# A change to a kernel

A Trainium2 kernel in Tile. Each change is traced through the code before it is run; then its result is given, and at the end why.

## The inputs

From the reference program:

~~~python
D_MODEL = 1024
BATCH = 1
SEQ = 1024
DEPTH = 2
HEAD_DIM = 64
A_Q_HEADS = 8
A_KV_HEADS = 2
WINDOW = 128
ROPE_DIM = HEAD_DIM // 4
ROPE_THETA = 500000.0
B_HEADS = 4
B_DK = 64
B_DV = 64
C_HEADS = 4
C_DK = 64
C_DV = 64
CONV_WIDTH = 4
CHUNK = 64
D_FF = -(-8 * D_MODEL // (3 * 256)) * 256
D_MIX = A_Q_HEADS * HEAD_DIM + B_HEADS * B_DV + C_HEADS * C_DV
C_CONV_CH = C_HEADS * (2 * C_DK + C_DV)
IN_SIZES = (A_Q_HEADS * HEAD_DIM, A_KV_HEADS * HEAD_DIM, A_KV_HEADS * HEAD_DIM,
            B_HEADS * B_DK, B_HEADS * B_DK, B_HEADS * B_DV, B_HEADS * B_DV,
            C_CONV_CH, C_HEADS * C_DV, C_HEADS, C_HEADS)
D_IN = sum(IN_SIZES)
NORM_EPS = 1e-6
kernel_name = 'hybrid_swa_hgrn2_gdn_block'
_drawn_inputs = setup_inputs
def setup_inputs(seed: int = 0) -> dict:
    key = jax.random.key(seed)
    ks = jax.random.split(key, 24)
    f32 = jnp.float32
    def nrm(k, shape, scale):
        return jax.random.normal(k, shape, f32) * scale
    x = nrm(ks[0], (BATCH, SEQ, D_MODEL), 1.0)
    c = nrm(ks[1], (BATCH, D_MODEL), 1.0)
    positions = jnp.broadcast_to(jnp.arange(SEQ, dtype=jnp.int32)[None, :], (BATCH, SEQ))
    ada_w = nrm(ks[2], (DEPTH, D_MODEL, 6 * D_MODEL), 0.5 * D_MODEL ** -0.5)
    ada_b = nrm(ks[3], (DEPTH, 6 * D_MODEL), 0.02)
    norm_mix = 1.0 + nrm(ks[4], (DEPTH, D_MODEL), 0.05)
    w_in = nrm(ks[5], (DEPTH, D_MODEL, D_IN), D_MODEL ** -0.5)
    attn_q_norm = 1.0 + nrm(ks[6], (DEPTH, HEAD_DIM), 0.05)
    attn_k_norm = 1.0 + nrm(ks[7], (DEPTH, HEAD_DIM), 0.05)
    attn_sinks = nrm(ks[8], (DEPTH, A_Q_HEADS), 1.0)
    hgrn_lb_logits = nrm(ks[9], (DEPTH, B_HEADS * B_DK), 1.0)
    hgrn_out_norm = 1.0 + nrm(ks[10], (DEPTH, B_DV), 0.05)
    gdn_conv_w = nrm(ks[11], (DEPTH, CONV_WIDTH, C_CONV_CH), CONV_WIDTH ** -0.5)
    gdn_a_log = jnp.log(jax.random.uniform(ks[12], (DEPTH, C_HEADS), f32, 1.0, 16.0))
    dt = jnp.exp(jax.random.uniform(ks[13], (DEPTH, C_HEADS), f32, math.log(1e-3), math.log(1e-1)))
    gdn_dt_bias = dt + jnp.log(-jnp.expm1(-dt))
    gdn_out_norm = 1.0 + nrm(ks[14], (DEPTH, C_DV), 0.05)
    w_out = nrm(ks[15], (DEPTH, D_MIX, D_MODEL), D_MIX ** -0.5)
    norm_ffn = 1.0 + nrm(ks[16], (DEPTH, D_MODEL), 0.05)
    w_gate = nrm(ks[17], (DEPTH, D_MODEL, D_FF), D_MODEL ** -0.5)
    w_up = nrm(ks[18], (DEPTH, D_MODEL, D_FF), D_MODEL ** -0.5)
    w_down = nrm(ks[19], (DEPTH, D_FF, D_MODEL), D_FF ** -0.5)
    return {'x': x, 'c': c, 'positions': positions, 'ada_w': ada_w, 'ada_b': ada_b,
            'norm_mix': norm_mix, 'w_in': w_in, 'attn_q_norm': attn_q_norm,
            'attn_k_norm': attn_k_norm, 'attn_sinks': attn_sinks, 'hgrn_lb_logits': hgrn_lb_logits,
            'hgrn_out_norm': hgrn_out_norm, 'gdn_conv_w': gdn_conv_w, 'gdn_a_log': gdn_a_log,
            'gdn_dt_bias': gdn_dt_bias, 'gdn_out_norm': gdn_out_norm, 'w_out': w_out,
            'norm_ffn': norm_ffn, 'w_gate': w_gate, 'w_up': w_up, 'w_down': w_down}
def setup_inputs(seed=0):
    import zlib
    import numpy as np
    out = dict(_drawn_inputs(seed))
    spreads = {}
    factors = {'norm_mix': 2.692,
     'attn_q_norm': 8.0,
     'attn_k_norm': 8.0,
     'attn_sinks': 64.0,
     'hgrn_out_norm': 6.624,
     'gdn_out_norm': 8.0,
     'norm_ffn': 2.793}
    for name, (base, spread) in spreads.items():
        noise = np.random.default_rng([zlib.crc32(name.encode()), seed]).standard_normal(out[name].shape)
        drawn = base * np.exp(spread * noise) if base else spread * noise
        out[name] = __import__('jax').numpy.asarray(drawn.astype(out[name].dtype))
    for name, factor in factors.items():
        out[name] = (out[name] * factor).astype(out[name].dtype)
    return out
~~~

## The kernel

This version passes the check below. Parts that the changes do not touch are left out, as marked.

~~~python
import math
from contextlib import ExitStack
import concourse.bass as bass
import concourse.tile as tile
from concourse import mybir
from concourse._compat import with_exitstack
from concourse.masks import make_identity
F32 = mybir.dt.float32
F32R = mybir.dt.float32r
I32 = mybir.dt.int32
U8 = mybir.dt.uint8
AF = mybir.ActivationFunctionType
ALU = mybir.AluOpType
AX = mybir.AxisListType
PSUM = bass.MemoryType.PSUM
DRAM = bass.MemoryType.DRAM
D = 1024
S = 1024
DEPTH = 2
DFF = 2816
HT = 512
NB = 4
EPS = 1e-6
INV_FREQ = [1.0, 0.1939227432012558, 0.03760603070259094, 0.007292664609849453,
            0.0014142135623842478, 0.00027424818836152554, 5.3182957344688475e-05,
            1.0313385246263351e-05]
LEVELS = [32, 16, 8, 4, 2, 1]
HALVES = [64] + LEVELS
NL = len(HALVES)
LN_FLOOR = 60
LN_FLOOR_LN = 60 * math.log(2.0)
C_AQ, C_AK, C_CB, C_KK, C_LF, C_BV, C_BG, C_CG = 0, 512, 768, 776, 1032, 1288, 1544, 1800
TMW = 2056
N_A, N_B, N_C = 54, 40, 82
W_AQ, W_AK, W_BQ, W_BF, W_BV, W_BG, W_CQ, W_CG, W_CB = 0, 512, 768, 1024, 1280, 1536, 1792, 2560, 2816
def bc(ap, shape):
    return ap.broadcast_to(tuple(shape))
class K:
    pass
def rsqrt(k, out, in_, n, scale, eps):
    V = k.nc.vector
    sm = k.small
    v = sm.tile([128, 16], F32, name="rs_v", tag="rs")[:, :n]
    y = sm.tile([128, 16], F32, name="rs_y", tag="rs")[:, :n]
    t = sm.tile([128, 16], F32, name="rs_t", tag="rs")[:, :n]
# ... lines 46 to 53 left out
def build_consts(k, positions):
    nc, tc = k.nc, k.tc
    cp = k.const
    G, V = nc.gpsimd, nc.vector
    t1 = k.mp.tile([128, 1024], F32, name="h_ld")
    t2 = k.mp.tile([128, 6, 128], F32, name="cv").rearrange("p a t -> p (a t)")
# ... lines 60 to 68 left out
    k.identr = cp.tile([128, 128], F32R, name="identr")
    V.tensor_copy(k.identr, idt)
    k.ident = k.identr.bitcast(F32)
    k.ones = cp.tile([128, 128], F32, name="ones")
    G.memset(k.ones, 1.0)
    yield
    def sel(ap, pattern, base, cm):
        G.affine_select(out=ap, in_=ap, pattern=pattern, compare_op=ALU.is_ge, fill=0.0,
                        base=base, channel_multiplier=cm)
    G.memset(mc, 1.0)
# ... lines 79 to 86 left out
    k.mc = cp.tile([128, NL + 1, 128], F32R, name="mcr")
    V.tensor_copy(k.mc, mc)
    k.tri = cp.tile([128, 128], F32, name="tri")
    V.tensor_copy(k.tri, mc[:, NL, :])
    G.memset(k.tri[0:64, 64:128], 0.0)
    k.lmask = cp.tile([128, 7, 64], U8, name="lmask")
    k.lmask0 = cp.tile([128, 64], F32, name="lmask0")
# ... lines 94 to 107 left out
    k.cst = cp.tile([128, 128], F32R, name="cst")
    k.cst2 = cp.tile([128, 128], F32R, name="cst2")
# ... lines 110 to 114 left out
    k.incl = cp.tile([128, 64], F32, name="incl")
    k.nstrict = cp.tile([128, 64], F32, name="nstrict")
# ... lines 117 to 125 left out
    k.amask = cp.tile([128, 128], U8, name="amask")
# ... lines 127 to 129 left out
    k.cm = cp.tile([128, 2], F32, name="cm")
# ... lines 131 to 133 left out
    k.ma1 = cp.tile([128, 1], F32, name="ma1")
# ... lines 135 to 141 left out
    k.delta = cp.tile([128, 4, 32], F32, name="delta")
# ... lines 143 to 153 left out
    rem = 2 * math.pi
    parts = []
    for _ in range(4):
        e2 = math.floor(math.log2(rem)) - 7
        v = math.floor(rem / 2.0 ** e2) * 2.0 ** e2
        parts.append(v)
        rem -= v
    parts.append(rem)
    for v in parts:
        V.scalar_tensor_tensor(out=ang, in0=nn, scalar=-v, in1=ang, op0=ALU.mult, op1=ALU.add)
    lim = float.fromhex("0x1.921fb4p+1")
    V.tensor_scalar(out=ang, in0=ang, scalar1=lim, scalar2=-lim, op0=ALU.min, op1=ALU.max)
    k.sin2 = cp.tile([128, 8, 2, 8], F32, name="sin2")
    k.cos2 = cp.tile([128, 8, 2, 8], F32, name="cos2")
# ... lines 168 to 173 left out
    k.kring = cp.tile([128, 4, 2, 128], F32R, name="kring")
    k.vring = cp.tile([128, 2, 128], F32, name="vring")
    k.sB = cp.tile([128, 2, 128], F32, name="sB")
    k.sC = cp.tile([128, 2, 128], F32, name="sC")
def layer_consts(k, l, w):
    nc = k.nc
    V = nc.vector
    lp = k.lconst
    c = K()
    row = lambda ap, n: bass.AP(tensor=ap.tensor, offset=ap.offset, ap=[[0, 128], [1, n]])
    c.gq = lp.tile([128, 2, 64], F32, name="gq")
    nc.sync.dma_start(out=c.gq[:, 0, :], in_=row(w["attn_q_norm"][l], 64))
    nc.sync.dma_start(out=c.gq[:, 1, :], in_=row(w["attn_k_norm"][l], 64))
    c.sink = lp.tile([128, 8], F32, name="sink")
    nc.sync.dma_start(out=c.sink, in_=row(w["attn_sinks"][l], 8))
    c.gbc = lp.tile([128, 2, 64], F32, name="gbc")
    nc.sync.dma_start(out=c.gbc[:, 0, :], in_=row(w["hgrn_out_norm"][l], 64))
    nc.sync.dma_start(out=c.gbc[:, 1, :], in_=row(w["gdn_out_norm"][l], 64))
    nc.gpsimd.tensor_scalar(out=c.gbc, in0=c.gbc, scalar1=0.5, scalar2=None, op0=ALU.mult)
    c.nega = lp.tile([128, 4], F32, name="nega")
    nc.sync.dma_start(out=c.nega, in_=row(w["gdn_a_log"][l], 4))
    nc.scalar.activation(c.nega, c.nega, AF.Exp)
    nc.gpsimd.tensor_scalar(out=c.nega, in0=c.nega, scalar1=-1.0, scalar2=None, op0=ALU.mult)
    c.dt = lp.tile([128, 4], F32, name="dt")
    nc.sync.dma_start(out=c.dt, in_=row(w["gdn_dt_bias"][l], 4))
    c.cw = lp.tile([128, 6, 4], F32, name="cw")
    nc.sync.dma_start(out=c.cw, in_=w["gdn_conv_w"][l])
    c.lb = c.k1 = None
    if l > 0:
        c.lb = lp.tile([128, 256], F32, name="lb")
        c.k1 = lp.tile([128, 256], F32, name="k1")
# ... lines 205 to 208 left out
        V.tensor_tensor(out=mx, in0=e[:, 0, :], in1=e[:, 1, :], op=ALU.max)
        V.tensor_tensor(out=e, in0=e, in1=bc(mx[:, None, :], (128, DEPTH, 256)), op=ALU.subtract)
        nc.scalar.activation(e, e, AF.Exp)
        V.tensor_tensor(out=mx, in0=e[:, 0, :], in1=e[:, 1, :], op=ALU.add)
        V.reciprocal(mx, mx)
        V.tensor_tensor(out=e, in0=e, in1=bc(mx[:, None, :], (128, DEPTH, 256)), op=ALU.mult)
        V.tensor_tensor(out=c.lb, in0=e[:, 0, :], in1=e[:, 1, :], op=ALU.add)
        V.tensor_tensor(out=c.lb, in0=c.lb, in1=e[:, 0, :], op=ALU.subtract)
        V.tensor_scalar(out=c.k1, in0=c.lb, scalar1=-1.0, scalar2=1.0, op0=ALU.mult, op1=ALU.add)
    return c
def attention(k, lc, h, src, r2):
    nc, tc = k.nc, k.tc
    V, A, G, T = nc.vector, nc.scalar, nc.gpsimd, nc.tensor
# ... lines 222 to 224 left out
    qs = mp.tile([128, 4, 2, 64], F32R, name="a_qs")
    qT = mp.tile([128, 4, 128], F32R, name="a_qT")
    ks = mp.tile([128, 2, 2, 2, 64], F32R, name="a_ks")
# ... lines 228 to 231 left out
    sq = mp.tile([128, 10, 64], F32, name="a_sq")
    def load(b):
        at = r2[:, 2560 + 768 * (b % 2):3328 + 768 * (b % 2)]
        nc.sync.dma_start(out=at, in_=tmr[b, :, 0:768])
        return at
    nxt = load(0)
    yield 3.0
    for b in range(NB):
# ... lines 240 to 248 left out
        ss = k.small.tile([128, 10], F32, name="a_ss")
        V.tensor_reduce(out=ss, in_=sq, op=ALU.add, axis=AX.X)
        rs = k.small.tile([128, 10], F32, name="a_rs")
        rsqrt(k, rs, ss, 10, 1.0 / 64, EPS)
        rq = k.small.tile([128, 8], F32, name="a_rq")
# ... lines 254 to 266 left out
        V.tensor_tensor(out=ps_, in0=xr, in1=s16, op=ALU.mult)
        V.tensor_tensor(out=qk[:, :, 0:8], in0=pc[:, :, 0:8], in1=ps_[:, :, 8:16], op=ALU.subtract)
        V.tensor_tensor(out=qk[:, :, 8:16], in0=pc[:, :, 8:16], in1=ps_[:, :, 0:8], op=ALU.add)
        yield 4.0
        A.activation(ks[:, :, 0], bc(qk[:, 8:10, None, :], (128, 2, 2, 64)), AF.Copy)
        for u in range(2):
            V.tensor_tensor(out=ks[:, :, 1, u, :], in0=qk[:, 8:10, :],
                            in1=ks[:, :, 0, u, :].bitcast(F32), op=ALU.subtract)
        def split_q(g):
            A.activation(qs[:, :, 0, :], qk[:, 4 * g:4 * g + 4, :], AF.Copy)
            V.tensor_tensor(out=qs[:, :, 1, :], in0=qk[:, 4 * g:4 * g + 4, :],
                            in1=qs[:, :, 0, :].bitcast(F32), op=ALU.subtract)
        split_q(0)
        yield 2.0
        pk = k.pb.tile([128, 4, 128], F32R, name="pk", tag="b")
# ... lines 282 to 284 left out
        den = k.small.tile([128, 8], F32, name="a_den")
        yield 0.5
        po = k.pb.tile([128, 4, 128], F32, name="po", tag="b")
        for g in range(2):
            pq = k.pb.tile([128, 4, 128], F32R, name="pq", tag="b")
# ... lines 290 to 297 left out
            for j0 in range(0, 4, 2):
                psc = k.pb.tile([128, 2, 2, 128], F32, name="psc", tag="b")
                for jj in range(2):
                    j = j0 + jj
                    for i in range(2):
# ... lines 303 to 305 left out
                        else:
                            T.matmul(psc[:, jj].rearrange("p a b -> p (a b)"), qT[:, j, :],
                                     k.kring[:, 2 * g + i].rearrange("p a b -> p (a b)"),
                                     start=(i == 0), stop=(i == 1))
                if not first:
                    A.activation(sc[:, j0:j0 + 2, :], psc[:, :, 1 - cur, :], AF.Copy)
                V.copy_predicated(sc[:, j0:j0 + 2, :], bc(k.amask[:, None, :], (128, 2, 128)), psc[:, :, cur, :])
            yield 1.5
            mx = k.small.tile([128, 4], F32, name="a_mx")
# ... lines 315 to 317 left out
            nm = k.small.tile([128, 4], F32, name="a_nm")
# ... lines 319 to 323 left out
            es_ = k.small.tile([128, 4], F32, name="a_es")
# ... lines 325 to 331 left out
            pt = k.pb.tile([128, 4, 128], F32, name="pt", tag="b")
# ... lines 333 to 335 left out
            G.affine_select(out=ptc, in_=ptc, pattern=[[0, 4], [1, 128]],
                            compare_op=ALU.is_ge, fill=0.0, base=0, channel_multiplier=-1)
            if not first:
                A.activation(ptp, pt, AF.Copy)
                G.affine_select(out=ptp, in_=ptp, pattern=[[0, 4], [-1, 128]],
# ... lines 341 to 343 left out
            T.matmul(og, k.vring[:, cur, 64 * g:64 * g + 64], ptc.rearrange("p a b -> p (a b)"),
                     start=True, stop=first)
            if not first:
                T.matmul(og, k.vring[:, 1 - cur, 64 * g:64 * g + 64],
                         ptp.rearrange("p a b -> p (a b)"), start=False, stop=True)
            if g == 0:
                yield 0.0
        ot = mp.tile([128, 4, 128], F32, name="a_ot", tag="fo")
# ... lines 352 to 354 left out
class Finish:
    def __init__(self, k, mixr, gate, t0, b, pt, junk, swapped=False):
        self.k, self.mixr, self.t0, self.b, self.pt, self.junk, self.swapped = k, mixr, t0, b, pt, junk, swapped
        self.g4 = gate.rearrange("p (h d) -> p h d", d=64)
        self.sq = k.mp.tile([128, 4, 64], F32, name="f_sq", tag="f1")
        self.ss = k.small.tile([128, 4], F32, name="f_ss")
    def part(self, po, rows=slice(0, 128)):
        nc = self.k.nc
        p4 = po.rearrange("p (h d) -> p h d", d=64)
        for j in range(4):
            nc.scalar.activation(self.junk[rows, j, :], p4[:, j, :], AF.Square, accum_out=self.ss[rows, j:j + 1])
        nc.vector.tensor_tensor(out=self.sq[rows], in0=p4, in1=self.g4[rows], op=ALU.mult)
    def rest(self):
        k = self.k
        nc = k.nc
        r = k.small.tile([128, 4], F32, name="f_r")
        rsqrt(k, r, self.ss, 4, 1.0 / 64, EPS)
        nc.vector.tensor_tensor(out=self.sq, in0=self.sq, in1=bc(r[:, :, None], (128, 4, 64)), op=ALU.mult)
        yield 6.0
        pt = self.pt()
        for p in range(2):
            nc.tensor.transpose(pt[:, p, :], self.sq[:, 2 * p:2 * p + 2, :].rearrange("p a b -> p (a b)"), k.ident)
        ot = k.mp.tile([128, 4, 128], F32, name="f_ot", tag="fo")
        if self.swapped:
# ... lines 379 to 384 left out
def hgrn(k, lc, l, h, src, r2):
    nc, tc = k.nc, k.tc
    V, A, G, T = nc.vector, nc.scalar, nc.gpsimd, nc.tensor
    tmr = src.tm.rearrange("(b p) c -> p b c", p=128)
    mixr = src.mix.rearrange("(a p) t -> p a t", p=128)
    E = r2[:, 0:2048].rearrange("p (a l t) -> p a l t", a=2, l=NL + 1)
# ... lines 391 to 397 left out
    ld = mp.tile([128, 1024], F32, name="h_ld")
    kk, lf, vv, gate = (ld[:, 256 * i:256 * i + 256] for i in range(4))
    def load(b):
        nc.sync.dma_start(out=ld[:, 0:512], in_=tmr[:, b, C_KK:C_KK + 512])
    load(0)
    yield 3.0
    for b in range(NB):
        nc.sync.dma_start(out=ld[:, 512:1024], in_=tmr[:, b, C_BV:C_BV + 512])
        nc.sync.dma_start(out=qT, in_=src.bq.rearrange("(a p) t -> p a t", p=128)[:, :, 128 * b:128 * b + 128])
        lfh = mp.tile([128, 256], F32R, name="h_lfh")
        A.activation(lfh, lf, AF.Copy)
        lfl = mp.tile([128, 256], F32R, name="h_lfl")
        V.tensor_tensor(out=lfl, in0=lf, in1=lfh.bitcast(F32), op=ALU.subtract)
        yield 1.5
        pk = k.pb.tile([128, 2, 128], F32, name="hpk", tag="b")
# ... lines 413 to 415 left out
        for p in range(2):
            for hf in range(2):
                pd = k.pb.tile([128, 512], F32, name="pd", tag="b")
# ... lines 419 to 423 left out
        pe = k.pb.tile([128, 256], F32, name="pe", tag="b")
# ... lines 425 to 438 left out
        for lv in ((0, 1, 2, 3), (4, 5, 6)):
            pl = [k.pb.tile([128, 4, 2, 64], F32, name=f"pl{r}", tag="b") for r in range(2)]
# ... lines 441 to 466 left out
        po = k.pb.tile([128, 256], F32, name="hpo", tag="b")
        pu = k.pb.tile([128, 2, 128], F32, name="hpu", tag="b")
# ... lines 469 to 488 left out
        fin = Finish(k, mixr, gate, 4, b, lambda: k.pb.tile([128, 2, 128], F32, name="hf_pt", tag="b"),
# ... lines 490 to 492 left out
def gdn(k, lc, h, src, r4):
    nc, tc = k.nc, k.tc
    V, A, G, T = nc.vector, nc.scalar, nc.gpsimd, nc.tensor
    tmr = src.tm.rearrange("(b p) c -> p b c", p=128)
    mixr = src.mix.rearrange("(a p) t -> p a t", p=128)
    TT = r4[0][:, 0:512].rearrange("p (h t) -> p h t", h=4)
    CT = r4[0][:, 512:1024].rearrange("p (h t) -> p h t", h=4)
    AD = r4[1].rearrange("p (j c) -> p j c", c=32)
# ... lines 501 to 504 left out
    L = r4[3][:, 768:1024].rearrange("p (h d) -> p h d", h=4)
    RR = k.mp.tile([128, 2, 4, 64], F32, name="g_RR")
# ... lines 507 to 511 left out
    def load(b):
        cv = mp.tile([128, 6, 128], F32, name="cv")
        nc.sync.dma_start(out=cv, in_=src.cv.rearrange("(a p) t -> p a t", p=128)[:, :, 128 * b:128 * b + 128])
        return cv
    cb = mp.tile([128, NB, 8], F32, name="cb")
    nc.sync.dma_start(out=cb, in_=tmr[:, :, C_CB:C_CB + 8])
    be = mp.tile([128, NB, 4], F32, name="be")
    bh = mp.tile([128, NB, 4], F32, name="bh")
    gg = mp.tile([128, NB, 4], F32, name="gg")
    t1 = mp.tile([128, NB, 4], F32, name="gt1")
# ... lines 522 to 532 left out
    gm = mp.tile([128, NB, 2, 4], F32, name="gm")
# ... lines 534 to 537 left out
    pg = k.pc.tile([128, 64], F32, name="pg", tag="c")
# ... lines 539 to 542 left out
    eg = mp.tile([128, 2, NB, 4], F32, name="eg")
    A.activation(eg.rearrange("p a b h -> p (a b h)"), pg[:, 0:32], AF.Exp)
    gl = mp.tile([128, NB, 2, 2], F32, name="gl")
# ... lines 546 to 548 left out
    ggh = mp.tile([128, NB, 4], F32R, name="ggh")
    V.tensor_copy(ggh, gg)
    ggl = mp.tile([128, NB, 4], F32R, name="ggl")
    V.tensor_tensor(out=ggl, in0=gg, in1=ggh.bitcast(F32), op=ALU.subtract)
    yield 1.0
    hm = lambda hh: (hh % 2) * 2 + hh // 2
    fl = lambda ap: ap.rearrange("p a b -> p (a b)")
    for b in range(NB):
        for c in range(2):
            nc.sync.dma_start(out=gate[64 - 64 * c:128 - 64 * c, :], in_=tmr[64 * c:64 * c + 64, b, C_CG:C_CG + 256])
        pa = k.pc.tile([128, 2, 4, 64], F32, name="pa", tag="c")
        pv = k.pc.tile([128, 4, 64], F32, name="pv", tag="c")
# ... lines 561 to 566 left out
        sq = mp.tile([128, 8, 64], F32, name="g_sq", tag="g2")
        ss = k.small.tile([128, 8], F32, name="g_ss")
# ... lines 569 to 571 left out
        rr = k.small.tile([128, 8], F32, name="g_rr")
# ... lines 573 to 581 left out
        kd = mp.tile([128, 4, 64], F32, name="g_kd")
        G.tensor_tensor(out=kd, in0=kn, in1=bc(eg[:, 1, b, :, None], (128, 4, 64)), op=ALU.mult)
        qd = mp.tile([128, 4, 64], F32, name="g_qd")
        V.tensor_tensor(out=qd, in0=qn, in1=bc(eg[:, 0, b, :, None], (128, 4, 64)), op=ALU.mult)
        grs = []
        for nm, gs in (("grh", ggh), ("grl", ggl)):
            gr = mp.tile([128, 4, 64], F32R, name=nm)
# ... lines 589 to 594 left out
        p1 = k.pc.tile([128, 4, 128], F32, name="g_p1", tag="c")
        p2 = k.pc.tile([128, 2, 128], F32, name="g_p2", tag="c")
# ... lines 597 to 605 left out
        pd = k.pc.tile([128, 4, 64], F32, name="g_pd", tag="c")
# ... lines 607 to 609 left out
        Li = mp.tile([128, 4, 64], F32, name="g_Li", tag="g1b")
# ... lines 611 to 613 left out
        pkk = [k.pc.tile([128, 2, 128], F32, name=f"pkk{r}", tag="c") for r in range(2)]
# ... lines 615 to 620 left out
        AT = mp.tile([128, 4, 64], F32, name="g_AT", tag="g1")
        qkT = mp.tile([128, 2, 2, 64], F32, name="g_qkT")
# ... lines 623 to 625 left out
        at_d = mp.tile([128, 4, 32], F32, name="at_d")
# ... lines 627 to 632 left out
        U = mp.tile([128, 4, 32], F32, name="g_U")
        G.tensor_copy(U, k.delta)
        for j in range(31, 0, -1):
# ... lines 636 to 647 left out
            if j == 28:
                p3 = k.pc.tile([128, 2, 2, 64], F32, name="g_p3", tag="c")
                for j in range(2):
                    T.transpose(fl(p3[:, j]), fl(qd[:, 2 * j:2 * j + 2, :]), k.ident)
                A.activation(wq[:, :, 1:3, :], p3, AF.Copy)
        for q in range(4):
            rows = slice(32 * q, 32 * q + 32)
            V.transpose(TT[rows, :, 32 * q:32 * q + 32].rearrange("p m (i w) -> p i m w", w=8), fl(U[rows]))
        yield 2.0
        px = k.pc.tile([128, 2, 4, 64], F32, name="g_px", tag="c")
        for hh in range(4):
            T.matmul(px[:, :, hh, :], TT[:, hm(hh), :], RR[:, :, hh, :], start=True, stop=True)
        x1 = mp.tile([128, 2, 4, 64], F32, name="g_x1", tag="g2")
        A.activation(x1, px, AF.Copy)
        yield 1.0
        pz = k.pc.tile([128, 2, 4, 64], F32, name="g_pz", tag="c")
        for hh in range(4):
            T.matmul(pz[:, :, hh, :], CT[:, hm(hh), :], x1[:, :, hh, :], start=True, stop=True)
        V.tensor_tensor(out=RR, in0=RR, in1=pz, op=ALU.add)
        yield 1.0
        px2 = k.pc.tile([128, 2, 4, 64], F32, name="g_px2", tag="c")
        for hh in range(4):
            T.matmul(px2[:, :, hh, :], TT[:, hm(hh), :], RR[:, :, hh, :], start=True, stop=True)
        wu = mp.tile([128, 2, 4, 64], F32, name="g_wu", tag="g2")
        A.activation(wu, px2, AF.Copy)
        yield 1.0
        pw = k.pc.tile([128, 2, 2, 64], F32, name="g_pw", tag="c")
        for p in range(2):
            T.transpose(fl(pw[:, p]), fl(wu[:, 0, 2 * p:2 * p + 2, :]), k.ident)
        A.activation(wq[:, :, 0:4:3, :], pw, AF.Copy)
        yield 1.0
        vn = mp.tile([128, 4, 64], F32, name="g_vn", tag="g1b")
        fin = Finish(k, mixr, gate, 6, b, lambda: k.pc.tile([128, 2, 128], F32, name="gf_pt", tag="c"), wu[:, 0], True)
        for c in range(2):
            cols = slice(64 * c, 64 * c + 64)
            oth = slice(64 - 64 * c, 128 - 64 * c)
            pop = k.pc.tile([128, 512], F32, name="g_po", tag="c")
            pq = pop[:, 0:256]
            pu = pop[:, 256:384].rearrange("p (a d) -> p a d", a=2)
            for p in range(2):
                T.matmul(pq[:, 128 * p:128 * p + 128], fl(wq[:, p, 2 * c:2 * c + 2, :]), k.sC[:, p, :],
                         start=(p == 0), stop=False, skip_group_check=True)
            V.tensor_tensor(out=fl(vn[cols]), in0=fl(wu[cols, 1]), in1=pq[cols], op=ALU.subtract)
            yield 0.8
            for p in range(2):
                for r in range(2):
                    hh = 2 * p + r
                    T.matmul(pu[64 * r:64 * r + 64, p, :], kd[cols, hh, :], vn[cols, hh, :],
                             start=False, stop=True, skip_group_check=True)
            for p in range(2):
                for r in range(2):
                    hh = 2 * p + r
                    T.matmul(pq[oth, 64 * hh:64 * hh + 64], qkT[cols, r, p, :], vn[cols, hh, :],
                             start=False, stop=True, skip_group_check=True)
            for p in range(2):
                for r in range(2):
                    rows = slice(64 * r, 64 * r + 64)
                    sv = k.sC[rows, p, 64 * r:64 * r + 64]
                    V.scalar_tensor_tensor(out=sv, in0=sv, scalar=gl[rows, b, c, p:p + 1],
                                           in1=pu[rows, p, :], op0=ALU.mult, op1=ALU.add)
            fin.part(pq[oth], oth)
            yield 1.0
        yield from fin.rest()
class Dense:
    def __init__(self, k):
        self.k = k
    def load(self, spec, into=None):
        k = self.k
        nc = k.nc
        kind, shp, parts = spec
        raw = k.wp.tile([128, 1056], F32, name="wraw")
        n = shp[0] * shp[1]
        v = raw[:, 0:n].rearrange("p (a b) -> p a b", a=shp[0])
        for sub, ap in parts:
            nc.sync.dma_start(out=sub(v), in_=ap)
        if kind == "raw":
            return v
        if into:
            hi, lo = into
        else:
            hi = k.wp.tile([128, 1056], F32R, name="whi")
            lo = k.wp.tile([128, 1056], F32R, name="wlo")
        nc.scalar.activation(hi[:, 0:n], raw[:, 0:n], AF.Copy)
        nc.vector.tensor_tensor(out=lo[:, 0:n], in0=raw[:, 0:n], in1=hi[:, 0:n].bitcast(F32), op=ALU.subtract)
        vw = lambda t: t[:, 0:n].rearrange("p (a b) -> p a b", a=shp[0])
        return vw(hi), vw(lo)
    def run(self, pieces, ahead=3):
        units = [(i, u) for i, (us, fn) in enumerate(pieces) for u in us]
        got = [[] for _ in pieces]
        nxt = done = 0
        for i, (us, fn) in enumerate(pieces):
            while nxt < len(units) and nxt < done + max(ahead, len(us)):
                pi, u = units[nxt]
                got[pi].append(self.load(u))
                nxt += 1
            fn(*got[i])
            got[i] = None
            done += len(us)
def whole(ap):
    return [(lambda v: v, ap)]
def unit(ap, a, b):
    return ("w", (a, b), whole(ap))
def mm3(k, out, lh, ll, rh, rl, first, last):
    T = k.nc.tensor
    T.matmul(out, lh, rh, start=first, stop=False)
    T.matmul(out, lh, rl, start=False, stop=False)
    T.matmul(out, ll, rh, start=False, stop=last)
    k.tick(0.64 if out.shape[-1] > 300 else 0.32)
def stg(k, name):
    return k.stg.tile([128, 512], F32, name=name, tag="stg")
def slot(k, which, name, dt=F32R):
    return k.act.tile([128, 8, HT], dt, name=name, tag=which)
class Norm:
    def __init__(self, k):
        self.k = k
    def sq(self, m, x):
        k = self.k
        if m == 0:
            self.acc = k.stg.tile([128, HT], F32, name="n_acc", tag="nacc", bufs=1)
            k.nc.scalar.activation(self.acc, x, AF.Square)
        else:
            sq = stg(k, "n_sq")
            k.nc.scalar.activation(sq, x, AF.Square)
            k.nc.vector.tensor_tensor(out=self.acc, in0=self.acc, in1=sq, op=ALU.add)
    def stat(self):
        k = self.k
        ps = k.pd.tile([128, 4], F32, name="n_ps", tag="d")
        for b in range(4):
            k.nc.tensor.matmul(ps[:, b:b + 1], self.acc[:, 128 * b:128 * b + 128], k.ones[:, 0:1], start=True, stop=True)
        r = k.small.tile([128, 4], F32, name="n_r")
        rsqrt(k, r, ps, 4, 1.0 / D, EPS)
        self.rd = self.acc.rearrange("p (b t) -> p b t", b=4)
        k.nc.vector.tensor_tensor(out=self.rd, in0=bc(k.ident[:, None, :], (128, 4, 128)),
                                  in1=bc(r[:, :, None], (128, 4, 128)), op=ALU.mult)
    def apply(self, x, acol, bcol, which, done):
        k = self.k
        nc = k.nc
        pr = k.pd.tile([128, HT], F32, name="n_pr", tag="d")
        nc.tensor.matmul(pr, k.ones, self.rd.rearrange("p b t -> p (b t)"), start=True, stop=True)
        hi = slot(k, "hi" + which, "hhi")
        lo = slot(k, "lo" + which, "hlo")
        done(hi, lo)
        for i in range(8):
            xn = stg(k, "n_xn")
            nc.vector.tensor_tensor(out=xn, in0=x[i], in1=pr, op=ALU.mult)
            nc.scalar.activation(hi[:, i, :], xn, AF.Identity, bias=bcol[:, i:i + 1], scale=acol[:, i:i + 1])
            nc.gpsimd.tensor_scalar(out=xn, in0=xn, scalar1=acol[:, i:i + 1], scalar2=bcol[:, i:i + 1],
                                    op0=ALU.mult, op1=ALU.add)
            nc.vector.tensor_tensor(out=lo[:, i, :], in0=xn, in1=hi[:, i, :].bitcast(F32), op=ALU.subtract)
            if i < 7:
                yield
def p_pieces(k, l, h, lc, st):
    nc = k.nc
    V, A, G, T = nc.vector, nc.scalar, nc.gpsimd, nc.tensor
    dst = st.dst
    wf, wt, wk = k.w["w_in_f"][l], k.w["w_in_t"][l], k.w["w_in_k"][l]
    tmr = dst.tm.rearrange("(b p) c -> p b c", p=128)
    out = []
    st.conv_ev = []
    def fm_mm(u):
        hi, lo = st.h
        ps = k.pd.tile([128, HT], F32, name="p_fm", tag="d")
        for i in range(8):
            mm3(k, ps, u[0][:, i, :], u[1][:, i, :], hi[:, i, :], lo[:, i, :], i == 0, i == 7)
        return ps
    def conv(j):
        def grab(ps, xin):
            A.activation(xin[:, 3:515], ps, AF.Copy)
            if h == 0:
                G.memset(xin[:, 0:3], 0.0)
            else:
                G.tensor_copy(xin[:, 0:3], k.carry[:, j, :])
            G.tensor_copy(k.carry[:, j, :], xin[:, 512:515])
        def ev(xin):
            cw = lc().cw
            acc = stg(k, "ca")
            A.activation(acc, xin[:, 0:512], AF.Copy, scale=cw[:, j, 0:1])
            for q in range(1, 4):
                V.scalar_tensor_tensor(out=acc, in0=xin[:, q:q + 512], scalar=cw[:, j, q:q + 1], in1=acc,
                                       op0=ALU.mult, op1=ALU.add)
            th = xin[:, 0:HT]
            A.activation(th, acc, AF.Tanh, scale=0.5)
            V.scalar_tensor_tensor(out=acc, in0=th, scalar=1.0, in1=acc, op0=ALU.add, op1=ALU.mult)
            nc.sync.dma_start(out=dst.cv[128 * j:128 * j + 128, :], in_=acc)
        def fn(u):
            ps = fm_mm(u)
            xin = k.stg.tile([128, 516], F32, name="cx", tag="cx", bufs=1)
            grab(ps, xin)
            ev(xin)
        st.conv_ev.append((grab, ev))
        return fn
    def bq(j):
        def fn(u):
            ps = fm_mm(u)
            o = stg(k, "bqo")
            A.activation(o, ps, AF.Copy)
            nc.sync.dma_start(out=dst.bq[128 * j:128 * j + 128, :], in_=o)
        return fn
    def put(o, b0, per, c0, n):
        nc.sync.dma_start(out=tmr[:, b0:b0 + per, c0:c0 + n], in_=o.rearrange("p (b c) -> p b c", b=per))
    def ev_copy(c0, n):
        def fn(ps, b0, per):
            o = stg(k, "tmo")[:, 0:per * n]
            A.activation(o, ps, AF.Copy)
            put(o, b0, per, c0, n)
        return fn
    def ev_gate(c0, gi):
        def fn(ps, b0, per):
            o = stg(k, "tmg")
            A.activation(o, ps, AF.Tanh, scale=0.5)
            V.scalar_tensor_tensor(out=o, in0=o, scalar=1.0, in1=ps, op0=ALU.add, op1=ALU.mult)
            o3 = o.rearrange("p (h d) -> p h d", d=64)
            G.tensor_tensor(out=o3, in0=o3, in1=bc(lc().gbc[:, gi:gi + 1, :], (128, 8, 64)), op=ALU.mult)
            put(o, b0, per, c0, 256)
        return fn
# ... lines 863 to 882 left out
    def tm(n, ev):
        def fn(ua, ub):
            hi, lo = st.h
            per = 2 if n <= 256 else 1
            for b0 in range(0, NB, per):
                ps = k.pd.tile([128, HT], F32, name="p_tm", tag="d")
                for bi in range(per):
                    b = b0 + bi
                    for i in range(8):
                        u = (ua, ub)[i // 4]
                        mm3(k, ps[:, n * bi:n * bi + n], hi[:, i, 128 * b:128 * b + 128], lo[:, i, 128 * b:128 * b + 128],
                            u[0][:, i % 4, :], u[1][:, i % 4, :], i == 0, i == 7)
                ev(ps[:, 0:per * n], b0, per)
        return fn
    def tmu(ap, n):
        return [unit(ap[half], 4, n) for half in range(2)]
    for j in range(6):
        out.append(([unit(wf[j], 8, 128)], conv(j)))
# ... lines 901 to 911 left out
def new_x(k, m):
    return k.xp.tile([128, HT], F32, name="xt", tag="xt")
def o_pieces(k, l, h, st, lead):
    nc = k.nc
    V, T = nc.vector, nc.tensor
    wo = k.w["w_out"][l]
    out = []
    def fn_(m0, n):
        def fn(*us):
            hi, lo = st.mix
            pss = [k.pd.tile([128, HT], F32, name="o_ps", tag="d") for _ in us]
            for ks in ((6, 7), (4, 5), (0, 1, 2, 3)):
                for ps, u in zip(pss, us):
                    for i in ks:
                        mm3(k, ps, u[0][:, i, :], u[1][:, i, :], hi[:, i, :], lo[:, i, :], i == 6, i == 3)
            for m, ps in zip(range(m0, m0 + n), pss):
                if st.xslot and m == 0:
                    st.xt = slot(k, st.xslot, "xs", F32)
                x = st.xt[:, m, :] if st.xslot else new_x(k, m)
# ... lines 931 to 935 left out
    m = 0
    while m < 8:
        n = lead if m == 0 else 1
        out.append(([unit(wo[m + i], 8, 128) for i in range(n)], fn_(m, n)))
        m += n
    return out
def f_pieces(k, l, h, st, final):
    nc = k.nc
    V, A, T = nc.vector, nc.scalar, nc.tensor
    wg, wu, wd = k.w["w_gate"][l], k.w["w_up"][l], k.w["w_down"][l]
    NF = DFF // 128
# ... lines 947 to 954 left out
    def gu(f):
        def fn(ug, uu):
            hi, lo = st.hf
            pss = []
            for u in (ug, uu):
                ps = k.pd.tile([128, HT], F32, name="gu_ps", tag="d")
                for i in range(8):
                    mm3(k, ps, u[0][:, i, :], u[1][:, i, :], hi[:, i, :], lo[:, i, :], i == 0, i == 7)
                pss.append(ps)
            t = stg(k, "g_t")
# ... lines 965 to 967 left out
            gt = k.gp.tile([128, 2, HT], F32R, name="gt", tag="gt")
            A.activation(gt[:, 0, :], t, AF.Copy)
            V.tensor_tensor(out=gt[:, 1, :], in0=t, in1=gt[:, 0, :].bitcast(F32), op=ALU.subtract)
            st.g[f] = gt
        return fn
    def down(fs, m, last):
        def fn(u):
            n = len(fs)
            ps = k.pd.tile([128, HT], F32, name="dn_ps", tag="d")
            for i, f in enumerate(fs):
# ... lines 978 to 990 left out
    for gi, fs in enumerate(groups):
        for f in fs:
            out.append(([unit(wg[f], 8, 128), unit(wu[f], 8, 128)], gu(f)))
        for m in range(8):
            out.append(([unit(wd[m, :, fs[0]:fs[-1] + 1, :], len(fs), 128)],
                        down(fs, m, gi == ng - 1)))
    return out
def store_out(k, h, m, x):
    k.nc.sync.dma_start(out=k.out[h, m], in_=x)
def x_load(k, st, h, f):
    x = new_x(k, f)
    k.nc.sync.dma_start(out=x, in_=k.w["x"][h, f])
    st.x0.append(x)
    st.np.sq(f, x)
def ada_unit(k, l, j):
    return ("raw", (8, 128), [(lambda v: v.rearrange("p a c -> p (a c)"), k.w["ada_w"][l, j])])
def first_pieces(k, st, np_, bcg, lcs):
    nc, T, V, A = k.nc, k.nc.tensor, k.nc.vector, k.nc.scalar
    mod, adab = k.mod[0], k.adab[0]
    who = "VVVGVGVVVGVVVGVV"
# ... lines 1011 to 1016 left out
    def aload():
        i = len(raws) // 2
        for q in (1, 0):
            raw = k.gp.tile([128, D], F32, name="adag", tag="gt")
            nc.sync.dma_start(out=raw, in_=k.w["ada_w"][0, 8 * q + i])
            raws.append(raw)
    def ada(i):
        if len(raws) <= 2 * i:
            aload()
        for q in (1, 0):
            ada_dot(k, raws[2 * i + 1 - q], mod[:, 8 * q + i:8 * q + i + 1], who[2 * i + 1 - q] == "G")
        m2, b2 = (t[:, 0:16].rearrange("p (q m) -> p q m", q=2)[:, :, i] for t in (mod, adab))
        V.tensor_tensor(out=m2, in0=m2, in1=b2, op=ALU.add)
        V.scalar_tensor_tensor(out=k.am[0][:, i:i + 1], in0=mod[:, 8 + i:9 + i], scalar=1.0, in1=k.gain[0][:, 0, i:i + 1],
                               op0=ALU.add, op1=ALU.mult)
# ... lines 1032 to 1039 left out
    pr = k.pc.tile([128, HT], F32, name="n_pr", tag="c")
    T.matmul(pr, k.ones, st.np.rd.rearrange("p b t -> p (b t)"), start=True, stop=True)
    hi, lo = st.h = slot(k, "hiA", "hhi"), slot(k, "loA", "hlo")
    ps, us, at = [], [], []
    for i in range(8):
# ... lines 1045 to 1048 left out
        if i < np_:
            into = None if i >= 4 else (wh[:, 1024 * i:1024 * i + 1024], wl[:, 1024 * i:1024 * i + 1024])
            us.append(dn.load(unit(wf[i], 8, 128), into))
            ps.append((k.pd if i < 3 else k.pb).tile([128, HT], F32, name="p_fm", tag="d" if i < 3 else "b"))
# ... lines 1053 to 1056 left out
        A.activation(hi[:, i, :], xn, AF.Copy)
        V.tensor_tensor(out=lo[:, i, :], in0=xn, in1=hi[:, i, :].bitcast(F32), op=ALU.subtract)
        for p, u in enumerate(us):
            for a in range(at[p], i + 1):
                mm3(k, ps[p], u[0][:, a, :], u[1][:, a, :], hi[:, a, :], lo[:, a, :], a == 0, a == 7)
            at[p] = i + 1
    xin = slot(k, "hiB", "cxs", F32).rearrange("p a t -> p (a t)")
# ... lines 1064 to 1067 left out
def ada_flush(k):
    for l, j, n in k.ada_pend:
        m = k.mod[l][:, j:j + n]
        k.nc.vector.tensor_tensor(out=m, in0=m, in1=k.adab[l][:, j:j + n], op=ALU.add)
    k.ada_pend = []
def ada_dot(k, raw, out, pool=False):
    if pool:
        k.nc.gpsimd.tensor_tensor(out=raw, in0=raw, in1=k.cond, op=ALU.mult)
        k.nc.scalar.activation(raw, raw, AF.Copy, scale=0.5, accum_out=out)
    else:
        k.nc.vector.scalar_tensor_tensor(out=raw, in0=raw, scalar=0.5, in1=k.cond, op0=ALU.mult, op1=ALU.mult,
                                         accum_out=out)
def ada_bg(k, l, j):
    def fn(raw):
        ada_dot(k, raw.rearrange("p a c -> p (a c)"), k.mod[l][:, j:j + 1])
        p = k.ada_pend
        if p and p[-1][0] == l and p[-1][1] + p[-1][2] == j:
            p[-1] = (l, p[-1][1], p[-1][2] + 1)
        else:
            p.append((l, j, 1))
    return fn
def derive(k, l, which):
    V = k.nc.vector
    if which == 0:
        V.scalar_tensor_tensor(out=k.am[l], in0=k.mod[l][:, 8:16], scalar=1.0, in1=k.gain[l][:, 0, :], op0=ALU.add, op1=ALU.mult)
    elif which == 1:
        V.scalar_tensor_tensor(out=k.af[l], in0=k.mod[l][:, 32:40], scalar=1.0, in1=k.gain[l][:, 1, :], op0=ALU.add, op1=ALU.mult)
    elif which == 2:
        V.tensor_scalar(out=k.gth[l], in0=k.mod[l][:, 40:48], scalar1=0.5, scalar2=None, op0=ALU.mult)
def split_mix(k, src, which):
    nc = k.nc
    hi = slot(k, "hi" + which, "mhi")
    lo = slot(k, "lo" + which, "mlo")
    for i in (6, 7, 4, 5, 0, 1, 2, 3):
        raw = stg(k, "mraw")
        nc.sync.dma_start(out=raw, in_=src.mix[128 * i:128 * i + 128, :])
        nc.scalar.activation(hi[:, i, :], raw, AF.Copy)
        nc.vector.tensor_tensor(out=lo[:, i, :], in0=raw, in1=hi[:, i, :].bitcast(F32), op=ALU.subtract)
    return hi, lo
class Weaver:
    def __init__(self, gens):
        self.gens = []
        for g, n in gens:
            self.add(g, n)
    def add(self, g, n):
        self.gens.append([g, 0, n, 0.0])
    def step(self, now=1e9):
        while True:
            c = [v for v in self.gens if v[3] <= now]
            if not c:
                return False
            e = min(c, key=lambda v: v[1] / v[2])
            try:
                lat = next(e[0])
            except StopIteration:
                self.gens.remove(e)
                continue
            e[1] += 1
            e[3] = (now if now < 1e8 else 0.0) + lat
            return True
class Pace:
    def __init__(self):
        self.wv, self.rate, self.credit, self.clock, self.busy = None, 0.0, 0.0, 0.0, False
    def __call__(self, dt):
        self.clock += dt
        if self.wv is None or self.busy:
            return
        self.credit = min(self.credit + dt * self.rate, 6.0)
        self.busy = True
        while self.credit >= 1.0 and self.wv.step(self.clock):
            self.credit -= 1.0
            self.clock += 0.4
        if not self.wv.gens:
            self.wv = None
        self.busy = False
def chain(*fs):
    for f in fs:
        yield from f()
@with_exitstack
def tile_hybrid(ctx, tc, names, aps, out):
    nc = tc.nc
    k = K()
    k.nc, k.tc = nc, tc
    w = k.w = dict(zip(names, aps))
    k.out = out
    tp = lambda **kw: ctx.enter_context(tc.tile_pool(**kw))
    k.const = tp(name="const", bufs=1)
    k.small = tp(name="small", bufs=4)
    k.lconst = tp(name="lconst", bufs=1)
    k.xp = tp(name="xp", bufs=10)
    k.act = tp(name="act", bufs=1)
    k.wp = tp(name="wp", bufs=3)
    k.stg = tp(name="stg", bufs=3)
    k.pd = tp(name="pd", bufs=3, space=PSUM)
    k.pb = tp(name="pb", bufs=3, space=PSUM)
    k.pc = tp(name="pc", bufs=2, space=PSUM)
    k.dram = tp(name="dram", bufs=1, space=DRAM)
    k.carry = k.const.tile([128, 6, 3], F32, name="carry")
    k.cond = k.const.tile([128, D], F32, name="cond")
    k.mod, k.adab, k.gain, k.am, k.af, k.gth = [], [], [], [], [], []
    nc.sync.dma_start(out=k.cond, in_=bass.AP(tensor=w["c"].tensor, offset=w["c"].offset, ap=[[0, 128], [1, D]]))
    for l in range(DEPTH):
        k.mod.append(k.const.tile([128, 48], F32, name=f"mod{l}"))
        k.adab.append(k.const.tile([128, 48], F32, name=f"adab{l}"))
        nc.scalar.dma_start(out=k.adab[l], in_=w["ada_b"][l])
        k.gain.append(k.const.tile([128, 2, 8], F32, name=f"gain{l}"))
        for i, n in enumerate(("norm_mix", "norm_ffn")):
            nc.scalar.dma_start(out=k.gain[l][:, i, :], in_=w[n][l])
        k.am.append(k.const.tile([128, 8], F32, name=f"am{l}"))
        k.af.append(k.const.tile([128, 8], F32, name=f"af{l}"))
        k.gth.append(k.const.tile([128, 8], F32, name=f"gth{l}"))
    k.xd = [[[w["x"][h, m] for m in range(8)] for h in range(2)]]
    k.xd += [[[k.dram.tile([128, HT], F32, name=f"xd{h}{m}") for m in range(8)] for h in range(2)]]
    k.gp = tp(name="gp", bufs=4)
    ct = k.gp.tile([128, D], F32, name="ct", tag="gt")
    nc.scalar.activation(ct, k.cond, AF.Tanh, scale=0.5)
    nc.vector.scalar_tensor_tensor(out=k.cond, in0=ct, scalar=1.0, in1=k.cond, op0=ALU.add, op1=ALU.mult)
    k.mp = tp(name="mp", bufs=1)
    k.tick = Pace()
    bcg = build_consts(k, w["positions"])
    lcs = []
    sts = {}
    for l in range(DEPTH):
        for h in range(2):
            s = sts[(l, h)] = K()
            s.g, s.x, s.x0 = {}, [], []
            s.nf, s.np = Norm(k), Norm(k)
            s.xslot = "hiA" if (l, h) == (DEPTH - 1, 1) else None
            s.nxt = None
            if l > 0:
                sts[(l - 1, h)].nxt = s
            s.dst = K()
            i = f"{l}{h}"
            s.dst.tm = k.dram.tile([HT, TMW], F32, name="tm" + i)
            s.dst.bq = k.dram.tile([256, HT], F32, name="bq" + i)
            s.dst.cv = k.dram.tile([768, HT], F32, name="cv" + i)
            s.dst.mix = k.dram.tile([1024, HT], F32, name="mix" + i)
    act = lambda fn: ([], fn)
    def xp(l, h):
        return sts[(0, h)].x0 if l == 0 else sts[(l - 1, h)].x
    def spread(gen):
        def fn():
            next(gen, None)
        return [act(fn) for _ in range(8)]
    def apply_p(l, h, which):
        def gen():
            s = sts[(l, h)]
            def done(hi, lo):
                s.h = hi, lo
            x = xp(l, h)
            m = 0
            for _ in s.np.apply(x, k.am[l], k.mod[l][:, 0:8], which, done):
                if l > 0:
                    nc.sync.dma_start(out=k.xd[l][h][m], in_=x[m])
                m += 1
                yield
            if l > 0:
                nc.sync.dma_start(out=k.xd[l][h][7], in_=x[7])
        return spread(gen())
    def apply_f(l, h, which):
        def gen():
            s = sts[(l, h)]
            def done(hi, lo):
                s.hf = hi, lo
            yield from s.nf.apply(s.x, k.af[l], k.mod[l][:, 24:32], which, done)
        return spread(gen())
    def stat_p(l, h):
        return act(lambda: sts[(l, h)].np.stat())
    def stat_f(l, h):
        return act(lambda: sts[(l, h)].nf.stat())
    def xu(f):
        return act(lambda: x_load(k, sts[(0, 1)], 1, f))
    def scr(which):
        t = slot(k, which, "scr", F32).rearrange("p a t -> p (a t)")
        return t
    def quart(t):
        return [t[:, 1024 * i:1024 * i + 1024] for i in range(4)]
    def begin_m(l, h, which):
        def fn():
            s = sts[(l, h)]
            r1, r2 = scr("hi" + which), scr("lo" + which)
            lc = lcs[l]
            s.wv = Weaver([(gdn(k, lc, h, s.dst, quart(r1)), N_C),
                           (chain(lambda: hgrn(k, lc, l, h, s.dst, r2),
                                  lambda: attention(k, lc, h, s.dst, r2)), N_A + N_B)])
        return act(fn)
    def begin_m_gdn(l, h):
        def fn():
            s = sts[(l, h)]
            r4 = [k.gp.tile([128, 2, HT], F32, name="scg", tag="gt").rearrange("p a t -> p (a t)") for _ in range(4)]
            s.wv = Weaver([(gdn(k, lcs[l], h, s.dst, r4), N_C)])
        return act(fn)
    def begin_m_rest(l, h, which):
        def fn():
            s = sts[(l, h)]
            r1, r2 = scr("hi" + which), scr("lo" + which)
            for v in s.wv.gens:
                v[1:3] = [0, v[2] - v[1]]
            s.wv.add(hgrn(k, lcs[l], l, h, s.dst, r2), N_B)
            s.wv.add(attention(k, lcs[l], h, s.dst, r1), N_A)
        return act(fn)
    def end_m(l, h):
        def fn():
            while sts[(l, h)].wv.step():
                pass
        return act(fn)
    def begin_o(l, h, which):
        def fn():
            sts[(l, h)].mix = split_mix(k, sts[(l, h)].dst, which)
        return act(fn)
    def ada(l, j):
        return ([ada_unit(k, l, j)], ada_bg(k, l, j))
    def weave(ps, extra):
        n = len(ps)
        r = []
        e = 0
        for i, p in enumerate(ps):
            r.append(p)
            while e < len(extra) and (e + 1) * n <= (i + 1) * len(extra):
                r.append(extra[e])
                e += 1
        return r
    def early(ps, acts):
        r = list(acts[:2])
        acts = acts[2:]
        for i, p in enumerate(ps):
            r.append(p)
            r += acts[:2]
            acts = acts[2:]
        return r + list(acts)
    def pace(key, steps, us):
        def fn():
            k.tick.wv, k.tick.rate = sts[key].wv, steps / us
        return act(fn)
    P = lambda l, h: p_pieces(k, l, h, lambda: lcs[l], sts[(l, h)])
    O = lambda l, h: o_pieces(k, l, h, sts[(l, h)], 3 if (l, h) == (0, 0) else 1)
    F = lambda l, h: f_pieces(k, l, h, sts[(l, h)], l == DEPTH - 1)
    der = lambda l, wh: act(lambda: (ada_flush(k), derive(k, l, wh)))
    new_lc = act(lambda: lcs.append(layer_consts(k, 1, w)))
    def rest_consts():
        for _ in bcg:
            pass
    TF, NS = 343.0, N_A + N_B + N_C
# ... lines 1311 to 1317 left out
    NP = 5
# ... lines 1319 to 1322 left out
    cvp = [0, 1, 3, 4, 5, 6]
    q = [u for i, u in enumerate(q) if i not in cvp[:NP]]
    nq = 7 - NP
    xs = [xu(i) for i in range(8)]
# ... lines 1327 to 1332 left out
    NQ = 3
# ... lines 1334 to 1359 left out
_INS = ["x", "c", "positions", "ada_w", "ada_b", "norm_mix", "w_in_f", "w_in_t", "w_in_k", "attn_q_norm", "attn_k_norm",
        "attn_sinks", "hgrn_lb_logits", "hgrn_out_norm", "gdn_conv_w", "gdn_a_log", "gdn_dt_bias", "gdn_out_norm",
        "w_out", "norm_ffn", "w_gate", "w_up", "w_down"]
def lay_in(inputs):
    import numpy as np
    a = {n: np.asarray(v) for n, v in inputs.items()}
    L = DEPTH
    def blocks(w, half=1):
        n = w.shape[-1]
        return w.reshape(L, half, D // (128 * half), 128, n).transpose(0, 1, 3, 2, 4)
    def cols(w):
        return w.reshape(L, 8, 128, -1, 128).transpose(0, 3, 2, 1, 4)
    w = a.pop("w_in")
    a["w_in_f"] = cols(np.concatenate([w[:, :, W_CQ:W_CQ + 768], w[:, :, W_BQ:W_BQ + 256]], axis=2))
    tm = (W_CG, W_BF, W_BV, W_BG, W_AQ, W_AQ + 256)
# ... lines 1375 to 1390 left out
def lay_out(o):
    import numpy as np
    return np.ascontiguousarray(o.transpose(0, 3, 1, 2).reshape(1, S, D))
def kernel(**inputs):
# ... lines 1395 to 1400 left out
    for name, a in lay_in(inputs).items():
        arrays[f"in_{name}_dram"] = a
        args.append(nc.dram_tensor(f"in_{name}_dram", a.shape, _mybir.dt.from_np(a.dtype), kind="ExternalInput").ap())
    out = nc.dram_tensor("out_0_dram", (2, 8, 128, HT), F32, kind="ExternalOutput").ap()
# ... lines 1405 to 1409 left out
~~~

## The check

Each version is built for the chip and then run in the instruction-level simulator with its race detector on. The run must end, and the outputs must be finite and agree with the reference within bounds. A version can fail by a data race, a semaphore race, a deadlock, NaN or inf, wrong values, a read of memory that it has not written, or a refusal by the build. The simulator fills memory that was never written with NaN and refuses most reads of bytes that still belong to an earlier tile. Tile gives a tile its slot at its first write; tiles of one tag take their slots in the order in which the code first writes them, while other ready work may be reordered; a deadlock over slots is found when the kernel is built.

## Change 1, to the kernel above

~~~diff
--- before.py
+++ after.py
@@ -727,8 +727,19 @@
         else:
             hi = k.wp.tile([128, 1056], F32R, name="whi")
             lo = k.wp.tile([128, 1056], F32R, name="wlo")
+        ap = parts[0][1]
+        key = ap.tensor.name, ap.offset
+        kept = k.kept.pop(key, None)
+        if kept is not None:
+            nc.gpsimd.dma_start(out=lo[:, 0:n], in_=kept)
         nc.scalar.activation(hi[:, 0:n], raw[:, 0:n], AF.Copy)
-        nc.vector.tensor_tensor(out=lo[:, 0:n], in0=raw[:, 0:n], in1=hi[:, 0:n].bitcast(F32), op=ALU.subtract)
+        while len(k.keep) > 1:
+            nc.sync.dma_start(**k.keep.pop(0))
+        if kept is None:
+            nc.vector.tensor_tensor(out=lo[:, 0:n], in0=raw[:, 0:n], in1=hi[:, 0:n].bitcast(F32), op=ALU.subtract)
+            k.kept[key] = k.dram.tile([128, n], F32, name=f"kept{len(k.seen)}")
+            k.seen.append(key)
+            k.keep.append(dict(out=k.kept[key], in_=lo[:, 0:n].bitcast(F32)))
         vw = lambda t: t[:, 0:n].rearrange("p (a b) -> p a b", a=shp[0])
         return vw(hi), vw(lo)
     def run(self, pieces, ahead=3):
@@ -1184,6 +1195,7 @@
     nc.vector.scalar_tensor_tensor(out=k.cond, in0=ct, scalar=1.0, in1=k.cond, op0=ALU.add, op1=ALU.mult)
     k.mp = tp(name="mp", bufs=1)
     k.tick = Pace()
+    k.kept, k.keep, k.seen = {}, [], []
     bcg = build_consts(k, w["positions"])
     lcs = []
     sts = {}
~~~

### Trace

1. The diff, in its order.
   - In `Dense.load`, `key = ap.tensor.name, ap.offset` identifies the weight block, and `k.kept.pop(key, None)` fetches a DRAM tile saved earlier.
   - If one is found, a gpsimd DMA writes `lo[:, 0:n]` from it.
   - `while len(k.keep) > 1` issues deferred stores from `lo` to DRAM on the sync queue.
   - The subtract on VectorE now runs only when `kept is None`. It is followed by a new DRAM tile `kept{len(k.seen)}` and a deferred store appended to `k.keep`.
   - In `tile_hybrid`, `k.kept, k.keep, k.seen = {}, [], []` is set before `build_consts`.
   - Touched: tags `whi` and `wlo` (3 slots each in `k.wp`), the `into` slices in first_pieces, and pool `dram`. No PSUM bank changes.

2. Names and operands. `k.dram` exists before any load, and `k.kept` is set before the printed `first_pieces` can be called. `ap.offset` and `ap.tensor` are already used by `row`. The load is F32 in DRAM to F32R in SBUF, which is a cast. The Trainium skill's DMA page says a float32r destination always casts and that casting belongs to SWDGE, issued from GpSimd; `nc.gpsimd.dma_start` meets that. The store bitcasts `lo` to F32, so both sides are F32 and the sync queue carries a plain copy. The values were already rounded to F32R by the subtract, so the second cast should change nothing. Legal on both sides.

3. Can one key stand for two different blocks? The units are `wf[j]`, `wo[m]`, `wg[f]`, `wu[f]`, `wd[m, :, fs[0]:fs[-1] + 1, :]` and the halves of `tmu`, each indexed under `[l]` first. Different layers, indices and groups give different offsets, and different tensors have different names. For `wd`, groups start at different `fs[0]` for one `m`. The shape `n` for a given key is the same each time, since both halves h run the same constructors. Keys do not collide.

4. `"raw"` units. `if kind == "raw": return v` comes before the new code, so `ada` units neither pop nor flush anything.

5. Does a deferred store outlive its `wlo` slot while all loads are new? By hand:
   - Load 0: keep is empty, subtract, keep = [0].
   - Load 1: length 1, no flush, keep = [0, 1].
   - Load 2: length 2, store 0 issued, keep = [1, 2].
   - Load 3: store 1 issued before the subtract that first writes lo3 into the slot of lo0. Store 0 was traced in load 2, so the reuse follows it.
   - A middle load i: the slot of lo(i-3) is taken, and its store was traced in load i-1.
   With new loads only, each store is traced before the write that replaces its source.

6. The same for loads that find a saved block. Take N as the last new load of a run, so keep = [N-1, N].
   - Load N+1 (kept): DMA into lo(N+1), which replaces lo(N-2), stored already. Then the loop issues store N-1, keep = [N].
   - Load N+2 (kept): replaces lo(N-1), stored. Length 1, no flush.
   - Load N+3 (kept): replaces lo(N) if it takes that slot. Store N is still not traced, because `len(k.keep) > 1` is false.
   A kept load appends nothing, so keep stays at [N] for as long as only kept loads come. Tile's release of lo(N) depends on all its accessors, so a later store N would have to be scheduled before a later tile could take the slot of lo(N). That is possible if the store is otherwise ready.

7. Does the kept tile have its data when it is read? The DRAM tile for N is written only by the entry in `k.keep`. That entry leaves the list only when a second entry is behind it, that is, when another new load has happened and a further load flushes. So the question is whether each block's second load comes after such a flush.

8. Test on the whole run. Printed pieces show P, O and F built per (l, h) with h in 0 and 1, and both halves of a layer use the same weights: `w_out[l]`, `w_gate[l]`, `w_up[l]`, `w_down[l]`, `w_in_f[l]`. Each block is loaded for h = 0 and again for h = 1. The order of the lists (lines 1334 to 1359) is left out, but one argument does not need it.
   - Let N be the last load in the whole program with `kept is None`. After it keep = [N-1, N] at most.
   - All later loads are kept and append nothing. The next one issues store N-1 and leaves [N].
   - No printed line drains the list after that: the only flush is the `while` in `load`, and no hunk adds one at the end of `tile_hybrid`.
   - Hence store N is never traced.
   - The block of N has its second use later, since the first load of a block is the new one and its partner half comes after. That load finds the key, because `k.kept[key]` is set at once, when the store is only queued, and it traces `dma_start(out=lo, in_=kept)`.
   This reads a DRAM tile that no instruction writes. Likely N is a `w_down` unit of layer 1, in F(1, 0), with F(1, 1) reading it, though any block would serve.

9. Could that read be saved by a subtract? `if kept is None:` is false, so no subtract writes `lo`. The matmuls in `mm3` would take `ll` from the unwritten tile.

10. Earlier occurrences. At the end of P(0, 0) the last block is pending too. If P(0, 1) reaches that block before a new load, its read is traced before its store. The store would then wait for the read, the read sits behind lo(N+3) in the `wlo` order, and if no other `wlo` slot came free, lo(N+3) would wait for the store to release lo(N): a circle that the build could report. Whether new loads come between rests on the left-out order, so it stays possible only.

11. The `into` path. For i < 4, `wh` and `wl` slices receive hi and lo, and the store reads `lo[:, 0:n]` of the slice. New units i = 2 to 4 and the remaining P pieces flush these. The act slot is released after them, so nothing breaks here.

12. Weighing. The read in step 8 follows on any order of pieces: a saved tile is announced at queueing time, while the last queued store is never issued. It is a read of memory that was never written. The slot circle of step 10 would be met at the build but hangs on unseen ordering; NaN would only be the consequence of the unwritten read. The forecast is a failure by a read of unwritten DRAM, with a deadlock as the runner-up.

Verdict before the run: it reads memory that it has not written, or goes out of bounds (chance of passing: 4 in 100).

### Result

The version produced NaN or inf.

~~~text
NonfiniteError: kept243_24231 has 49152 nan elements, 100%
~~~

## Trying a fix

Step 8 found this. The message's 49152 elements are 128 · 384, so `kept243` is likely a `w_down` block of three 128-column parts, and its number the last in `k.seen`. Every queued store must be traced before any saved block is read.

~~~diff
--- before.py
+++ after.py
@@ -732,4 +732,6 @@
         kept = k.kept.pop(key, None)
         if kept is not None:
+            while k.keep:
+                nc.sync.dma_start(**k.keep.pop(0))
             nc.gpsimd.dma_start(out=lo[:, 0:n], in_=kept)
         nc.scalar.activation(hi[:, 0:n], raw[:, 0:n], AF.Copy)
~~~

A found block now empties `k.keep` before `lo` is written or `kept` is read, so its store is traced first and Tile orders the read after it. At most two stores remain queued, and their `wlo` slots have not been taken again. Runs of new loads keep their old order. No tile or byte is added. The remaining risk is a fault hidden behind the NaN, in the F32 to F32R cast or in DMA ordering; it looks small. Chance of passing: 88 in 100.

The patched version passed the check.

The run passes, so the rest of the change builds and agrees with the reference; it was not run on a chip. The patch cures the fault and keeps the saved blocks. "Every queued store must be traced before any saved block is read" is too strong: that read needs only its own block's store. It gives up part of the deferral, since found blocks flush both entries. That 384 columns mean `w_down`, and that number 243 is last, are guesses at left-out lines.

## Why change 1 failed

The rule comes from the code and the check's text: never-written memory holds NaN, and a queued store is only a Python entry until `k.keep.pop(0)` issues it, while `k.kept[key]` makes the block visible at once. Before the change every non-raw load wrote its own `lo` with the subtract, so no load depended on an earlier one's store.

On a chip the same store is missing from the program, so `lo` would take stale DRAM bytes and the results would be harmed; not run.

The trace in hindsight. Step 8 decided it: "store N is never traced" while the key is already visible. Its guess "Likely N is a `w_down` unit of layer 1" agrees with 384 columns, although the layer is not shown by the message. Step 12 words the outcome as "a failure by a read of unwritten DRAM"; the check reported it as NaN, which step 12 had called only the consequence.

The slot counts of steps 5 and 6 hold on recount.

The circle of step 10 rested on left-out order and on no other `wlo` slot coming free: this build did not stop on it. The patched version issues all queued stores before it reads any saved block and before that load writes `lo`, so the read that came ahead of its own store in that circle is gone.

To carry over. When a change defers stores in a list that later calls flush, check what drains the final entries once no new ones arrive, and whether a lookup table announces the data before its store is issued.
